# A change to a kernel

A Trainium2 kernel in raw Bass. Each change is traced through the code before it is run; then its result is given, and at the end why.

## The inputs

From the reference program:

~~~python
D_MODEL = 1024
BATCH = 1
SEQ = 256
DEPTH = 1
N_HEADS_A = 8
HEAD_DIM = 64
WIDTH_A = N_HEADS_A * HEAD_DIM
IDX_HEADS = 8
IDX_DIM = 64
TOPK_MAX = 256
N_HEADS_B = 8
WIDTH_B = N_HEADS_B * HEAD_DIM
N_BUCKETS = 32
MAX_DISTANCE = 128
PEER_HEADS = 8
N_KEYS = 128
N_EXPERTS = N_KEYS * N_KEYS
PEER_QDIM = 256
PEER_HALF = PEER_QDIM // 2
PEER_TOPK = 16
Q_BLOCK = 128
TOK_CHUNK = 128
EPS = 1e-6
IN_SPLIT_SIZES = (WIDTH_A, WIDTH_A, WIDTH_A,
                  IDX_HEADS * IDX_DIM, IDX_DIM, IDX_HEADS,
                  WIDTH_B, WIDTH_B, WIDTH_B,
                  D_MODEL, D_MODEL)
IN_WIDTH = 3 * WIDTH_A + IDX_HEADS * IDX_DIM + IDX_DIM + IDX_HEADS + 3 * WIDTH_B + 2 * D_MODEL
N_META = 16
NORM_EPS = 1e-6
SSM_WIDTH = D_MODEL // 2
SSM_GROUP = 16
SSM_GROUPS = SSM_WIDTH // SSM_GROUP
SSM_STATE = 64
ML_WIDTH = D_MODEL
ML_HEADS = 4
ML_HEAD_DIM = ML_WIDTH // ML_HEADS
ML_CHUNK = 64
ML_CONV = 4
ML_QKV_BLOCK = 4
PEER_NKEYS = 128
PEER_HALF_2 = PEER_QDIM // 2
def setup_inputs(seed=0):
    out = dict(first_inputs(seed))
    for name, value in second_inputs(seed + 1).items():
        if name != "x":
            out[name + "_2"] = value
    return out
def setup_inputs(seed=0):
    import zlib
    import numpy as np
    out = dict(_drawn_inputs(seed))
    spreads = {}
    factors = {'b_ada': 3.443,
     'norm1_g': 2.896,
     'norm2_g': 2.737,
     'ssm_a_re_2': 64.0,
     'ssm_a_im_2': 39.536,
     'ssm_log_dt_2': 43.128,
     'ssm_b_re_2': 52.456,
     'ssm_b_im_2': 51.352,
     'ssm_c_re_2': 52.552,
     'ssm_c_im_2': 50.632,
     'ssm_w_glu_2': 11.217,
     'ssm_b_glu_2': 191.916,
     'ml_conv_b_2': 3.104,
     'ml_norm_g_2': 4.787,
     'norm2_g_2': 5.036,
     'final_norm_g_2': 21.984,
     'ml_skip_2': 3.291}
    for name, (base, spread) in spreads.items():
        noise = np.random.default_rng([zlib.crc32(name.encode()), seed]).standard_normal(out[name].shape)
        drawn = base * np.exp(spread * noise) if base else spread * noise
        out[name] = __import__('jax').numpy.asarray(drawn.astype(out[name].dtype))
    for name, factor in factors.items():
        out[name] = (out[name] * factor).astype(out[name].dtype)
    return out
~~~

## The kernel

This version passes the check below. Parts that the changes do not touch are left out, as marked.

~~~python
import math
from contextlib import ExitStack
import numpy as np
import concourse.bass as bass
from concourse import mybir
F32 = mybir.dt.float32
I32 = mybir.dt.int32
U32 = mybir.dt.uint32
ALU = mybir.AluOpType
ACT = mybir.ActivationFunctionType
AX = mybir.AxisListType
P = 128
D = 1024
KD = D // P
# ... lines 15 to 26 left out
NKEYS = 128
EPS = 1e-6
S5G, S5C, S5N = 32, 16, 64
# ... lines 30 to 35 left out
GATHERED = 96
SHARED, SETS = 4, 2
FRONT = GATHERED + SHARED
SPREAD_END = GATHERED + SHARED * SETS
DENSE = TOK - SPREAD_END
PLACE_FROM = 42
SHARED_TOKENS_AFTER = (4, 8)
GATES_FROM = 52
# ... lines 44 to 50 stand in the diff
ADA_SLOTS = 8
# ... lines 52 to 59 left out
BUFFERS = 4
# ... lines 61 to 130 left out
        self.sem, self.base = sem, CREDIT
    def at(self, n):
        return n + self.base
    def advance(self, n):
        self.base += n
# ... lines 136 to 143 left out
    def then(self, ins):
        self(ins)
        self.wait()
class K:
    pass
def load(k, sp, n):
    what, at, unit, size = LOADS[n]
# ... lines 151 to 158 left out
def refill(k, sp, n, used, counts, after=None):
# ... lines 160 to 267 left out
def opening_inputs(k, vecs, row, rel, pt):
    nc, args = k.nc, k.args
    by_act, by_dve, squared, totalled = k.act_emptied, k.dve_emptied, k.sq_ready, k.extra_tile
    evac = copy_to(k, pt)
    with ExitStack() as ctx:
# ... lines 273 to 275 left out
        with nc.Block() as block:
# ... lines 277 to 375 left out
            def _(dve):
# ... lines 377 to 387 left out
                def scale(c):
                    nc.vector.tensor_tensor(sq[:, c, :], x[:, c, :], rs[:, 0, :], ALU.mult).then_inc(k.scaled.sem, 1)
                dve.wait_ge(k.x_dma, 16)
                for n in range(2):
                    part = slice(4 * n, 4 * n + 4)
# ... lines 393 to 415 left out
    for sig in (by_act, by_dve):
        sig.advance(NIN1 // 2)
    for sig in (k.scaled, k.weights_ready):
        sig.advance(KD)
    for sig in (k.act_step, k.rooted, k.inverted, k.probs_ready, k.qk_ready, totalled):
# ... lines 421 to 490 left out
def block1_attention(k, pt, v, kit, wi, bias0, bias1, yt):
# ... lines 492 to 496 left out
    with ExitStack() as ctx:
        sb = lambda n, s: ctx.enter_context(nc.sbuf_tensor(n, s, F32))
# ... lines 499 to 509 left out
        qk, mid, prob, flipped, copied, valued, done = (k.qk_ready, k.weights_ready, k.probs_ready, k.trans_ready,
# ... lines 511 to 726 left out
    for sig in (qk, mid, prob, flipped, copied, valued, done):
        sig.advance(n_items)
    for sig in (logit, idx):
        sig.advance(n_idx)
    for sig in (idx_relu, idx_used):
        sig.advance(2 * n_idx)
    for sig in (k.extra_tile, k.extra_out):
        sig.advance(EXTRA)
    k.at += EXTRA // 2
def merge1(k, pt, yt, merged):
    nc = k.nc
    with ExitStack() as ctx:
        part = ctx.enter_context(nc.sbuf_tensor("part", [P, 4, TOK], F32))
# ... lines 740 to 790 left out
def project_and_square(k, src, gate, sq, root, held=None, late=False):
    nc = k.nc
    added, squared, made = k.dve_emptied, k.sq_ready, k.tile_ready
    first_late = ADA_IN1 + LATE_MERGE
    with nc.Block() as block:
# ... lines 796 to 817 left out
        def _(dve):
            if held is not None:
                gain, inverse = held
# ... lines 821 to 825 left out
            for i in range(KD):
                x, ps = k.x[:, i, META:], k.bank[i % 7][:, 0:TOK]
                dve.wait_ge(made.sem, made.at(i + 1))
                if gate is None:
                    nc.vector.tensor_tensor(x, ps, x, ALU.add).then_inc(added.sem, 1)
                else:
                    nc.vector.scalar_tensor_tensor(x, ps, gate[:, i:i + 1], x, ALU.mult, ALU.add).then_inc(added.sem, 1)
# ... lines 833 to 844 left out
        def _(act):
            nc.scalar.activation(k.eps[:, 1:2], k.eps[:, 0:1], ACT.Sqrt)
            for i in range(KD):
# ... lines 848 to 851 left out
                act.wait_ge(added.sem, added.at(i + 1))
                nc.scalar.activation(sq[:, i, :], k.x[:, i, META:], ACT.Square).then_inc(squared.sem, 1)
            act.wait_ge(k.probs_ready.sem, k.probs_ready.at(1))
            nc.scalar.activation(root, k.bank[7][:, 0:TOK], ACT.Sqrt, bias=k.eps[:, 0:1], scale=1.0 / D)
    k.at += KD // 2
# ... lines 857 to 863 stand in the diff
    NP, NS = GATHERED, SPREAD_END
    S = P // SHARED
    NB = NKEYS
# ... lines 867 to 870 left out
    GROUP, BUF = 4, 4
    NGROUPS = DENSE // GROUP
    after = [GATES_FROM + g * (LAST_GATES - GATES_FROM) // (NGROUPS - 1) for g in range(NGROUPS)]
# ... lines 874 to 883 stand in the diff
        work = sb("work", [P, 4096])
        rows = sb("expert_rows", [P, BUFFERS, 2 * D])
        picked = sb("picked", [P, 3, P])
        index = sb("expert_index", [P, TT, P], I32)
        best_i = sb("best_index", [P, LISTS, PK], U32)
        pos = sb("top_pos", [P, HALF, PK], U32)
        whole = sb("picked_int", [P, P], I32)
        htok = sb("h_tokens", [P, D])
        tmp = sb("expert_act", [P, 3, DENSE])
# ... lines 893 to 897 left out
        placed = sb("shared_pairs", [P, 2, SHARED * SETS])
# ... lines 899 to 941 left out
        pick = picked[:, :, :].rearrange("p a t -> p (a t)")
        root1, root2 = pick[:, 0:TOK], tmp[:, :, :].rearrange("p a t -> p (a t)")[:, 0:TALL]
        msq = pick[:, TOK:].rearrange("p (k t) -> p k t", t=META)
        inv1, inv2, inv12 = k.choice[:, 2, :], htok[:, 0:TALL], htok[:, TALL:TALL + TOK]
        both = htok[:, TALL + TOK:TALL + TOK + KD]
        g1, g2 = k.vec("final_g"), k.vec("norm1_g_2")
# ... lines 948 to 953 stand in the diff
                def load_ahead(c):
                    if c < AHEAD:
                        sp.dma_start(ahead_tile(c), k.args["ut" + layer][AHEAD_UPS[c], :, :]).then_inc(k.ahead_loaded[c], 16)
                sp.dma_start(rows[:, BUFFERS - 1, :], k.args["dense"][DENSE_AT["keys" + layer], :, :]).then_inc(k.keys_dma, 16)
# ... lines 958 to 961 left out
                if last:
                    for c in range(0, KD, 2):
                        sp.wait_ge(k.recip_ready.sem, k.recip_ready.at(c + 2))
                        sp.dma_start(out[:, c:c + 2, :], k.h[:, c:c + 2, 0:TOK]).then_inc(k.out_dma, 16)
                    sp.wait_ge(k.out_dma, 16 * KD // 2)
            @block.gpsimd
# ... lines 968 to 974 stand in the diff
                        pool.wait_ge(k.listed.sem, k.listed.at(2))
# ... lines 976 to 982 stand in the diff
            @block.tensor
            def _(pe):
# ... lines 985 to 996 left out
                def score(m):
                    tt, q = m // 4, m % 4
                    if m == 0:
                        pe.wait_ge(k.keys_dma, 16 * int(layer))
# ... lines 1001 to 1011 left out
                def up(e):
                    if e in AHEAD_UPS:
                        i = AHEAD_UPS.index(e)
                        pe.wait_ge(k.ahead_loaded[i], 16 * int(layer))
# ... lines 1016 to 1151 left out
            def _(act):
# ... lines 1153 to 1156 left out
                def geld(e):
# ... lines 1158 to 1165 left out
                def weigh_hots(g):
                    act.wait_ge(k.hots.sem, k.hots.at(g + 1))
                    for q in range(GROUP):
                        t = SPREAD_END + g * GROUP + q
                        ins = nc.scalar.activation(first[:, g % BUF, q, :], first[:, g % BUF, q, :], ACT.Copy,
                                                   scale=k.choice[:, 2, t:t + 1])
# ... lines 1172 to 1240 left out
                def widen(m):
                    tokens = slice(GATHERED + SHARED * m, GATHERED + SHARED * (m + 1))
                    nc.scalar.activation(wide.rearrange("p (k a b) -> p k a b", k=KD, a=SHARED),
                                         k.h[:, :, tokens].unsqueeze(3).broadcast_to([P, KD, SHARED, S]), ACT.Copy)\
                        .then_inc(k.widened.sem, 1)
                def shared_tokens(m):
                    for n in range(2):
                        act.wait_ge(k.flipped.sem, k.flipped.at(2 * m + n + 5))
# ... lines 1249 to 1256 stand in the diff
                    if p == late + 5:
# ... lines 1258 to 1267 left out
                for n in range(2):
                    act.wait_ge(k.joined.sem, k.joined.at(4 * n + 4))
# ... lines 1270 to 1275 left out
                act.wait_ge(k.totalled.sem, k.totalled.at(1))
# ... lines 1277 to 1282 left out
                for i in range(KD):
                    act.wait_ge(k.joined.sem, k.joined.at(KD + i + 1))
# ... lines 1285 to 1289 left out
                act.wait_ge(k.totalled.sem, k.totalled.at(2 if last else 3))
# ... lines 1291 to 1295 left out
            def _(dve):
                ch = Chain(dve, k.dve_step)
                def turn(n):
                    ch(nc.vector.tensor_copy(extra[(n - 1) * Q:n * Q, :], acc[X, :]))
                    ch.wait()
                    if n < 3:
                        ch(nc.vector.memset(acc[X, :], 0.0))
                        ch(nc.vector.tensor_copy(htok[X, :], htok[n * Q:(n + 1) * Q, :]))
                        ch.wait()
                def dot(p):
                    u = rows[:, p % BUFFERS, 0:D]
                    dve.wait_ge(k.row_dma[p % BUFFERS], 16 * (k.rows_taken + p // BUFFERS + 1))
                    nc.vector.tensor_tensor_reduce(u, u, htok[:, :] if p < NP else htok_shared[(p - NP) // SHARED], 1.0, 0.0, ALU.mult, ALU.add,
                                                   dots[:, p:p + 1]).then_inc(k.dotted.sem, 1)
                def add(p):
                    dve.wait_ge(k.paired.sem, k.paired.at(p + 1))
                    if p:
                        dve.wait_ge(k.added.sem, k.added.at(p))
                    v, total = rows[:, p % BUFFERS, D:], acc[:, :] if p < NP else acc_shared[(p - NP) // SHARED]
                    if p in (NP, NP + SHARED):
                        ins = nc.vector.tensor_scalar(total, v, pcoef[:, p:p + 1], None, ALU.mult)
                    else:
# ... lines 1318 to 1329 stand in the diff
                            nc.vector.tensor_tensor(acc[T, :], acc[T, :], extra[T, :], ALU.add).then_inc(k.summed.sem, 1)
# ... lines 1331 to 1350 left out
                def select(tt, half):
# ... lines 1352 to 1404 left out
                    if half:
                        if tt:
                            dve.wait_ge(k.copied.sem, k.copied.at(3))
                            shared = k.choice[:, :, GATHERED:SPREAD_END]
                            nc.vector.scalar_tensor_tensor(shared[:, 1, :], shared[:, 0, :], float(NKEYS), shared[:, 1, :],
                                                           ALU.mult, ALU.add).then_inc(k.coded.sem, 1)
# ... lines 1411 to 1433 left out
                def one_hots(g):
                    dve.wait_ge(k.gated.sem, k.gated.at(g - BUF + 1))
                    dve.wait_ge(k.copied.sem, k.copied.at(3 if SPREAD_END + (g + 1) * GROUP <= P else 4))
# ... lines 1437 to 1441 left out
                def multiply(g):
                    e = after[g] + 1
                    a = A[:, 0:e, g * GROUP:(g + 1) * GROUP]
# ... lines 1445 to 1456 stand in the diff
                    for kk in range(KD):
                        nc.vector.scalar_tensor_tensor(k.h[:, kk, half], k.x[:, kk, META + tt * P:META + (tt + 1) * P],
                                                       gain[:, kk:kk + 1], inverse[:, half], ALU.mult, ALU.mult)\
# ... lines 1460 to 1473 left out
                for e in range(GATES_FROM, NB + 2):
                    for g in groups_after(e + 2):
# ... lines 1476 to 1490 stand in the diff
                    if gate is None:
# ... lines 1492 to 1494 left out
                    ins.then_inc(k.joined.sem, 1)
                def scale_out(cols, n, lead):
                    dve.wait_ge(k.rooted.sem, k.rooted.at(n if last else 2 * n - 1))
                    ch.then(nc.vector.reciprocal(inv1[:, cols], root1[:, cols]))
                    if last:
                        for kk in range(KD):
                            ins = nc.vector.scalar_tensor_tensor(k.h[:, kk, cols], real(kk, cols), gain_out[:, kk:kk + 1],
                                                                 inv1[:, cols], ALU.mult, ALU.mult)
                            if n == 2:
                                ins.then_inc(k.recip_ready.sem, 1)
                        return
                    dve.wait_ge(k.totalled.sem, k.totalled.at(2 * n))
# ... lines 1507 to 1513 left out
                    for kk in range(KD):
                        nc.vector.scalar_tensor_tensor(k.h[:, kk, META + cols.start:META + cols.stop], real(kk, cols),
                                                       both[:, kk:kk + 1], inv12[:, cols], ALU.mult, ALU.mult)
                        if lead:
                            ins = nc.vector.scalar_tensor_tensor(k.h[:, kk, 0:META], meta[:, kk, :], g2[:, kk:kk + 1],
                                                                 inv2[:, 0:META], ALU.mult, ALU.mult)
                            if kk == KD - 1:
                                ins.then_inc(k.front_scaled.sem, 1)
# ... lines 1522 to 1531 left out
                for i in range(KD):
# ... lines 1533 to 1538 left out
                    if not last and i:
                        dve.wait_ge(k.joined.sem, k.joined.at(KD + i))
                        nc.vector.tensor_tensor(sq[:, i - 1, back], real(i - 1, back), real(i - 1, back), ALU.mult)\
                            .then_inc(k.dense_squared.sem, 1)
                if not last:
                    dve.wait_ge(k.joined.sem, k.joined.at(2 * KD))
                    nc.vector.tensor_tensor(sq[:, KD - 1, back], real(KD - 1, back), real(KD - 1, back), ALU.mult)\
                        .then_inc(k.dense_squared.sem, 1)
# ... lines 1547 to 1549 left out
    for sig in {scaled, normed}:
# ... lines 1551 to 1555 left out
    for sig in (k.shifted, k.exped, k.chosen):
        sig.advance(TT)
    for sig in (k.hots, k.spread, k.gated, k.evicted, k.multiplied):
        sig.advance(NGROUPS)
    for sig in (k.pre, k.geld, k.w_used):
        sig.advance(NB)
    k.weighed.advance(len(mixed))
    for sig in (k.dotted, k.carried, k.paired, k.added):
        sig.advance(NS)
    k.widened.advance(SETS)
    for sig in (k.summed, k.pool_step, k.coded, k.placed):
# ... lines 1567 to 1573 left out
    if last:
        k.recip_ready.advance(KD)
# ... lines 1576 to 1587 stand in the diff
    HG = S5G // 2
    with ExitStack() as ctx:
        pw = ctx.enter_context(nc.sbuf_tensor(k.name("s5_pw"), [P, 4, S5G], F32))
        t2 = mixed[:, :, :].rearrange("p a n -> p (a n)").rearrange("p (g m) -> p g m", g=HG)
        with nc.Block() as block:
# ... lines 1593 to 1596 left out
            def _(pe):
                for j in range(NTILES):
# ... lines 1599 to 1611 left out
                        ins = nc.tensor.matmul(out, left, right, start=kk == 0, stop=kk == KD - 1)
# ... lines 1613 to 1620 stand in the diff
                        nc.scalar.activation(ux[:, j, :], k.bank[(j + EARLY_BANK) % BANKS][:, 0:TALL], ACT.Copy).then_inc(k.act_emptied.sem, 1)
# ... lines 1622 to 1624 left out
                    if j == 20:
                        act.wait_ge(k.qk_ready.sem, k.qk_ready.at(1))
                        b = s5_input_blocks(s5)
                        for r in range(2):
                            own, opposite = k.const[:, C_GRP][:, r:r + 1], s5.opposite[:, r:r + 1]
# ... lines 1630 to 1643 stand in the diff
                ch.then(pool.memset(cgrp[:, :, :, :], 0.0))
                pool.wait_ge(k.qk_ready.sem, k.qk_ready.at(1))
                for n in range(2):
                    for r in range(2):
                        nc.gpsimd.tensor_copy(cgrp[:, n, :, 48 * r:48 * r + S5C],
                                              cfold[:, n, :, :].rearrange("p (i r) c -> p i r c", r=2)[:, :, r, :])
# ... lines 1650 to 1701 stand in the diff
                ch.then(nc.vector.tensor_tensor(cfold[:, 0, :, :], cfold[:, 0, :, :], cfold[:, 1, :, :], ALU.subtract))
                ch.then(nc.vector.tensor_tensor(cfold[:, 1, :, :], cr, fi, ALU.mult))
                ch.then(nc.vector.tensor_tensor(cr, ci, fr, ALU.mult))
# ... lines 1705 to 1734 left out
                    n *= 2
# ... lines 1736 to 1743 stand in the diff
    return s5.bgrp[:, :, :, :].rearrange("p a j m -> p (a j m)").rearrange("p (r n c m) -> p r n c m", r=2, n=2, c=4)
def s5_branch(k, ux, mixed, zg, s5):
    nc = k.nc
    rad, rot, cgrp, z, tin = s5.rad, s5.rot, s5.cgrp, s5.z, s5.tin
# ... lines 1748 to 1756 left out
    result, gate = k.bank[6], k.bank[7][:, 0:TOK]
# ... lines 1758 to 1859 left out
    for sig in (bu, bused, scanned):
# ... lines 1861 to 1865 left out
    for sig in (k.extra_tile, k.extra_out):
# ... lines 1867 to 1871 left out
    at = [0]
# ... lines 1873 to 1889 left out
    ml.late = (spare[:, 0:TOK], spare[:, TOK:2 * TOK - P + META])
    ml.den = spare[:, 512:512 + 2 * MH * TT].rearrange("p (a h t) -> p a h t", a=2, h=MH)
    ml.root = spare[:, 544:544 + 3 * MH * TT].rearrange("p (a h t) -> p a h t", a=3, h=MH)
    after = ml.bd.rearrange("p m n -> p (m n)")
# ... lines 1894 to 1898 left out
    ml.weigh, low = [], 0
# ... lines 1900 to 2086 left out
    for sig in (rowed, flipped):
        sig.advance(2)
    for sig in (k.sq_ready, k.recip_ready, k.act_step):
# ... lines 2090 to 2103 left out
def mlstm_heads(k, zg, ml):
    nc = k.nc
    scored, masked, decayed, weighed, summed, used, valued = (k.qk_ready, k.recip_ready, k.act_emptied, k.weights_ready,
# ... lines 2107 to 2110 left out
    qkv, vn, sel, rows, wcol, floor, weigh, late, skipped, ht = (ml.qkv, ml.vn, ml.sel, ml.rows, ml.wcol, ml.floor, ml.weigh,
# ... lines 2112 to 2117 left out
    with nc.Block() as block:
# ... lines 2119 to 2123 left out
        def _(pe):
# ... lines 2125 to 2143 left out
            def turn(h):
                pe.wait_ge(scaled.sem, scaled.at(2 * h + 2))
                for o in range(2):
                    for tt in range(TT):
                        ins = nc.tensor.transpose(k.bank[(2, 3, 0, 1)[h]][:, o * TOK + tt * P:o * TOK + (tt + 1) * P],
                                                  hz[:, h, tt, o * P:(o + 1) * P], k.const[:, C_ID])
                ins.then_inc(turned.sem, 1)
# ... lines 2151 to 2169 left out
        def _(act):
            def scale(h):
# ... lines 2172 to 2193 left out
        def _(dve):
# ... lines 2195 to 2208 left out
            def gate(h):
# ... lines 2210 to 2220 left out
            def invert(h):
                dve.wait_ge(rooted.sem, rooted.at(h + 1))
                nc.vector.reciprocal(root[:, 2, h, :], root[:, 1, h, :]).then_inc(inverted.sem, 1)
# ... lines 2224 to 2241 left out
    for sig in (summed, used, valued, turned, rooted, inverted):
        sig.advance(MH)
    for sig in (masked, decayed, weighed):
        sig.advance(3 * MH)
    for sig in (gated, squared, scaled):
        sig.advance(2 * MH)
    k.pool_step.advance(1)
SIGNALS = ("w_used", "tile_ready", "act_emptied", "dve_emptied", "dve_step", "act_step", "pool_step", "sq_ready",
# ... lines 2250 to 2256 stand in the diff
    def name(n):
# ... lines 2258 to 2260 left out
    with ExitStack() as ctx:
        sb = lambda n, s, d=F32: ctx.enter_context(nc.sbuf_tensor(n, s, d))
        k.counters = {n: Signal(ctx.enter_context(nc.semaphore(n))) for n in SIGNALS + PEER_SIGNALS}
        (k.w_used, k.tile_ready, k.act_emptied, k.dve_emptied, k.dve_step, k.act_step, k.pool_step, k.sq_ready,
         k.recip_ready, k.qk_ready, k.weights_ready, k.probs_ready, k.trans_ready, k.ada_done, k.bias_rows, k.extra_tile, k.extra_out, k.squared, k.rooted, k.inverted,
         k.scaled, k.turned) = (k.counters[n] for n in SIGNALS)
# ... lines 2267 to 2281 stand in the diff
        k.x = sb("x", [P, KD, TALL])
# ... lines 2283 to 2290 left out
        k.mod = sb("mod", [P, 6 * KD])
        k.gain = sb("gain", [P, 2, KD])
        k.choice = sb("choice", [P, 3, TOK])
        def done(what):
            return stop == what
        def finish(src):
            with nc.Block() as block:
                @block.sync
                def _(sp):
                    sp.dma_start(out, src).then_inc(k.out_dma, 16)
                    sp.wait_ge(k.out_dma, 16)
# ... lines 2302 to 2308 left out
        with ExitStack() as ctx1:
            sb1 = lambda n, s: ctx1.enter_context(nc.sbuf_tensor(n, s, F32))
# ... lines 2311 to 2327 left out
            if done("att"):
                return finish(yt[:, :, :])
            merge1(k, pt, yt, merged)
# ... lines 2331 to 2337 stand in the diff
            return finish(k.h[:, :, META:])
        with ExitStack() as ctx1:
            sb1 = lambda n, s: ctx1.enter_context(nc.sbuf_tensor(n, s, F32))
            zg = sb1("z_gates", [P, 24, TOK])
            mixed = sb1("mixed", [P, KD, TOK])
# ... lines 2343 to 2355 stand in the diff
                    s5.bm = sb3("s5_b", [P, 4, 2 * S5N])
                    s5.opposite = sb3("s5_opposite", [P, 2])
                    s5.z = sb3("s5_z", [P, 2, TALL])
# ... lines 2359 to 2390 left out
def layout(a):
# ... lines 2392 to 2402 left out
    part = lambda i: w[:, o[i]:o[i + 1]]
# ... lines 2404 to 2407 left out
    for at, i in ((0, 4), (64, 4), (128, 5)):
# ... lines 2409 to 2460 left out
def kernel(**inputs):
# ... lines 2462 to 2465 left out
    args = {n: nc.dram_tensor(f"in_{n}", x.shape, F32, kind="ExternalInput").ap() for n, x in arrays.items()}
# ... lines 2467 to 2470 left out
~~~

## The check

Each version is built for the chip and then run in the instruction-level simulator with its race detector on. The run must end, and the outputs must be finite and agree with the reference within bounds. A version can fail by a data race, a semaphore race, a deadlock, NaN or inf, wrong values, a read of memory that it has not written, or a refusal by the build. The simulator fills memory that was never written with NaN and refuses most reads of bytes that still belong to an earlier tile. The race detector takes semaphore waits and drains, with what follows from them, as order. Queue order serves between TensorE's matmuls and transposes, except in the row-tile case below; on another engine it does not order a compute instruction's write after an earlier compute instruction's read, whatever the distance. It also counts as data races, when nothing orders them, two engines on one PSUM bank and 32-partition quadrant, reads included; two matmuls from different row tiles of one tiling mode into one bank and quadrant; and two Pool instructions in which different Q7 cores both read or both write the same 16 partitions, the cores being counted from each operand's start partition. A wait on an engine's compute instruction covers its earlier compute instructions. Most reads of SBUF or PSUM bytes last written under another tensor's name are refused, padding included.

## Change 1, to the kernel above

~~~diff
--- before.py
+++ after.py
@@ -44,7 +44,7 @@
 LAST_GATES = 125
 EARLY_TILES, EARLY_BANK = 4, 2
 EARLY_PAIRS, IN_SELECT = 24, 20
-PAIR_AT = (3, 5, 7, 9, 11, 13, 15, 17, 19, 22, 24, 26, 28, 30, 32, 34, 36, 38, 40, 42, 45, 46, 48, 50)
+PAIR_AT = (3, 5, 7, 9, 11, 13, 15, 17, 19, 22, 24, 26, 28, 30, 32, 34, 36, 38, 40, 42, 45, 47, 51, 53)
 EXP_AFTER = 40
 CHOICE_AFTER = (6, 50)
 ADA_TILES = 6 * KD
@@ -857,7 +857,7 @@
     k.probs_ready.advance(1)
     for sig in (added, squared, made):
         sig.advance(KD)
-def peer_layer(k, layer, gelu, gate, gain, shift, out=None):
+def peer_layer(k, layer, gelu, gate, gain, shift, out=None, s5=None):
     nc = k.nc
     T, X = slice(0, GATHERED), slice(GATHERED, P)
     Q = P - GATHERED
@@ -874,10 +874,14 @@
     groups_after = lambda e: [g for g in range(NGROUPS) if after[g] == e]
     filled = [GROUP * sum(1 for g in range(NGROUPS) if after[g] < e) for e in range(NB)]
     mixed = [e for e in range(NB) if filled[e]]
-    pairs_in = lambda e: range(EARLY_PAIRS + max(0, e - GATES_FROM) // 2, EARLY_PAIRS + max(0, e + 1 - GATES_FROM) // 2)
+    turn_at = GATES_FROM + 1 + 2 * (Q - EARLY_PAIRS)
+    def pairs_in(e):
+        if e <= GATES_FROM or (e - GATES_FROM) % 2 == 0 or e == turn_at:
+            return []
+        return [EARLY_PAIRS + (e - GATES_FROM) // 2 - (1 if e > turn_at else 0)]
     pair_after = lambda e: [p for p in range(EARLY_PAIRS) if PAIR_AT[p] == e] + list(pairs_in(e))
     scores_after = lambda n: [n // 4 - 1] if n % 4 == 1 and n > 1 else []
-    late = EARLY_PAIRS + (NB - GATES_FROM) // 2
+    late = EARLY_PAIRS + (NB - GATES_FROM) // 2 - 1
     with ExitStack() as ctx:
         sb = lambda n, s, d=F32: ctx.enter_context(nc.sbuf_tensor(k.name(n), s, d))
         A = sb("expert_coef", [P, NB, DENSE])
@@ -948,6 +952,8 @@
         meta = k.x[:, :, 0:META]
         early_squares = 2 if last else 3 + KD
         real = lambda i, cols: k.x[:, i, META + cols.start:META + cols.stop]
+        par = pick[:, 0:3 * S5G].rearrange("p (a g) -> p a g", a=3)
+        scratch = pick[:, 3 * S5G:9 * S5G].rearrange("p (a g) -> p a g", a=6)
         with nc.Block() as block:
             @block.sync
             def _(sp):
@@ -968,7 +974,20 @@
             def _(pool):
                 pool.memset(acc[:, :], 0.0).then_inc(k.pool_step.sem, 1)
                 pool.wait_ge(k.listed.sem, k.listed.at(1))
+                def weigh(e):
+                    t = filled[e]
+                    pool.wait_ge(k.geld.sem, k.geld.at(e + 1))
+                    pool.wait_ge(k.evicted.sem, k.evicted.at(t // GROUP))
+                    nc.gpsimd.tensor_tensor(A[:, e, 0:t], tmp[:, e % 3, 0:t], A[:, e, 0:t], ALU.mult)\
+                        .then_inc(k.weighed.sem, 1)
+                done = [0]
+                def weigh_to(e):
+                    while done[0] < len(mixed) and mixed[done[0]] < e:
+                        weigh(mixed[done[0]])
+                        done[0] += 1
                 for p in range(NS):
+                    if p - BUFFERS + 1 > EARLY_PAIRS:
+                        weigh_to(next((e for e in range(GATES_FROM, NB) if p - BUFFERS + 1 in pairs_in(e)), NB) if p - BUFFERS + 1 < late else NB)
                     if p == BUFFERS - 1:
                         pool.wait_ge(k.scored.sem, k.scored.at(8))
                     if p == NP:
@@ -976,7 +995,7 @@
                     if p >= BUFFERS:
                         pool.wait_ge(k.added.sem, k.added.at(p - BUFFERS + 1))
                     if p > late + 1:
-                        pool.wait_ge(k.w_used.sem, k.w_used.at(3 * (p - late - 1)))
+                        pool.wait_ge(k.w_used.sem, k.w_used.at(59 * (p - late - 1) // 20))
                     pool.indirect_dma_start(rows[:, p % BUFFERS, :], None, table,
                                             bass.IndirectOffsetOnAxis(pindex[:, p:p + 1], 0))\
                         .then_inc(k.row_dma[p % BUFFERS], 16)
@@ -1249,8 +1268,19 @@
                         nc.scalar.activation(htok_shared[m][:, n * 512:(n + 1) * 512], k.bank[2 * m + n][:, :], ACT.Copy)\
                             .then_inc(k.copied.sem, 1)
                 act.wait_ge(k.gated.sem, k.gated.at(NGROUPS))
+                act.wait_ge(k.weighed.sem, k.weighed.at(len(mixed)))
                 widen(0)
+                if s5 is not None:
+                    act.dma_start(par, k.args["s5_par"]).then_inc(k.s5_par_dma, 16)
                 for p in range(late, NS):
+                    if s5 is not None and p == late + 8:
+                        act.wait_ge(k.s5_par_dma, 16)
+                        nc.scalar.activation(scratch[:, 0, :], par[:, 2, :], ACT.Exp).then_inc(k.s5_stepped.sem, 1)
+                    if s5 is not None and p == late + 11:
+                        act.wait_ge(k.s5_angled.sem, k.s5_angled.at(1))
+                        nc.scalar.activation(s5.phs[:, 1, :], scratch[:, 2, :], ACT.Sin)
+                        nc.scalar.activation(scratch[:, 3, :], scratch[:, 2, :], ACT.Sin, scale=0.5)
+                        nc.scalar.activation(scratch[:, 1, :], scratch[:, 1, :], ACT.Tanh).then_inc(k.s5_turned.sem, 1)
                     if p == late + 3:
                         shared_tokens(0)
                         widen(1)
@@ -1318,12 +1348,12 @@
                         ins = nc.vector.scalar_tensor_tensor(total, v, pcoef[:, p:p + 1], total, ALU.mult, ALU.add)
                     ins.then_inc(k.added.sem, 1)
                 def pair(p):
-                    if p:
+                    if p and p != Q:
                         add(p - 1)
                     if p == 0:
                         dve.wait_ge(k.copied.sem, k.copied.at(2))
                         dve.wait_ge(k.pool_step.sem, k.pool_step.at(1))
-                    elif p % Q == 0 and p <= NP:
+                    elif p % Q == 0 and Q < p <= NP:
                         dve.wait_ge(k.added.sem, k.added.at(p))
                         turn(p // Q)
                         if p == NP:
@@ -1445,12 +1475,6 @@
                     dve.wait_ge(k.evicted.sem, k.evicted.at(g + 1))
                     nc.vector.tensor_tensor(a, k.bank[4 + g % 3][:, :].rearrange("p (q n) -> p n q", q=GROUP)[:, 0:e, :], a,
                                             ALU.mult).then_inc(k.multiplied.sem, 1)
-                def weigh(e):
-                    t = filled[e]
-                    dve.wait_ge(k.geld.sem, k.geld.at(e + 1))
-                    dve.wait_ge(k.evicted.sem, k.evicted.at(t // GROUP))
-                    nc.vector.tensor_tensor(A[:, e, 0:t], tmp[:, e % 3, 0:t], A[:, e, 0:t], ALU.mult)\
-                        .then_inc(k.weighed.sem, 1)
                 for tt in range(TT):
                     half = slice(tt * P, (tt + 1) * P)
                     ch.then(nc.vector.reciprocal(inverse[:, half], root[:, half]))
@@ -1476,15 +1500,66 @@
                         one_hots(g)
                     for g in groups_after(e - 2):
                         multiply(g)
-                    if e - 1 in mixed:
-                        weigh(e - 1)
+                    if e == turn_at:
+                        add(Q - 1)
+                        dve.wait_ge(k.added.sem, k.added.at(Q))
+                        turn(1)
                     for p in pairs_in(e) if e < NB else ():
                         pair(p)
                 dve.wait_ge(k.placed.sem, k.placed.at(1))
                 ch(nc.vector.tensor_copy(pgate[:, NP:], placed[:, 1, :]))
                 nc.vector.tensor_copy(pindex[:, NP:], placed[:, 0, :]).then_inc(k.listed.sem, 1)
+                step = lambda i: scratch[:, i, :]
+                def s5_angles():
+                    turn_of = 2 * math.pi
+                    p1 = float(np.float32(round(turn_of * 256) / 256))
+                    p2 = float(np.float32(round((turn_of - p1) * 2 ** 20) / 2 ** 20))
+                    p3 = float(np.float32(turn_of - p1 - p2))
+                    dve.wait_ge(k.s5_stepped.sem, k.s5_stepped.at(1))
+                    ch.then(nc.vector.tensor_tensor(step(1), par[:, 0, :], step(0), ALU.mult))
+                    ch.then(nc.vector.tensor_tensor(step(2), par[:, 1, :], step(0), ALU.mult))
+                    ch.then(nc.vector.tensor_scalar(step(3), step(2), 1 / turn_of, None, ALU.mult))
+                    ch.then(nc.vector.tensor_copy(whole[:, 0:S5G], step(3)))
+                    ch.then(nc.vector.tensor_copy(step(3), whole[:, 0:S5G]))
+                    for part in (p1, p2, p3):
+                        ch.then(nc.vector.scalar_tensor_tensor(step(2), step(3), -part, step(2), ALU.mult, ALU.add))
+                    for sign in (1.0, -1.0):
+                        ch.then(nc.vector.tensor_scalar(step(3), step(2), sign, math.pi, ALU.mult, ALU.is_gt))
+                        ch.then(nc.vector.scalar_tensor_tensor(step(2), step(3), -sign * turn_of, step(2), ALU.mult, ALU.add))
+                    ch.then(nc.vector.tensor_scalar(step(2), step(2), math.pi, -math.pi, ALU.min, ALU.max))
+                    nc.vector.tensor_scalar(step(1), step(1), 0.5, None, ALU.mult).then_inc(k.s5_angled.sem, 1)
+                def s5_rotation():
+                    dve.wait_ge(k.s5_turned.sem, k.s5_turned.at(1))
+                    ch.then(nc.vector.tensor_scalar(step(4), step(1), -1.0, 1.0, ALU.mult, ALU.add))
+                    ch.then(nc.vector.reciprocal(step(5), step(4)))
+                    ch.then(nc.vector.scalar_tensor_tensor(step(4), step(1), 2.0, step(5), ALU.mult, ALU.mult))
+                    ch.then(nc.vector.tensor_scalar(s5.rad[:, :], step(4), 1.0, None, ALU.add))
+                    ch.then(nc.vector.tensor_tensor(step(5), step(3), step(3), ALU.mult))
+                    ch.then(nc.vector.tensor_scalar(s5.phs[:, 0, :], step(5), -2.0, 1.0, ALU.mult, ALU.add))
+                    ch.then(nc.vector.tensor_tensor(step(4), step(4), s5.phs[:, 0, :], ALU.mult))
+                    ch.then(nc.vector.scalar_tensor_tensor(step(4), step(5), -2.0, step(4), ALU.mult, ALU.add))
+                    ch.then(nc.vector.tensor_tensor(step(5), s5.rad[:, :], s5.phs[:, 1, :], ALU.mult))
+                def s5_factors():
+                    ch.then(nc.vector.tensor_tensor(step(0), par[:, 0, :], par[:, 0, :], ALU.mult))
+                    ch.then(nc.vector.tensor_tensor(step(1), par[:, 1, :], par[:, 1, :], ALU.mult))
+                    ch.then(nc.vector.tensor_tensor(step(0), step(0), step(1), ALU.add))
+                    ch.then(nc.vector.reciprocal(step(1), step(0)))
+                    ch.then(nc.vector.tensor_tensor(step(2), step(4), par[:, 0, :], ALU.mult))
+                    ch.then(nc.vector.tensor_tensor(step(3), step(5), par[:, 1, :], ALU.mult))
+                    ch.then(nc.vector.tensor_tensor(step(2), step(2), step(3), ALU.add))
+                    ch.then(nc.vector.tensor_tensor(s5.fold[:, 0, :], step(2), step(1), ALU.mult))
+                    ch.then(nc.vector.tensor_tensor(step(2), step(5), par[:, 0, :], ALU.mult))
+                    ch.then(nc.vector.tensor_tensor(step(3), step(4), par[:, 1, :], ALU.mult))
+                    ch.then(nc.vector.tensor_tensor(step(2), step(2), step(3), ALU.subtract))
+                    ch.then(nc.vector.tensor_tensor(s5.fold[:, 1, :], step(2), step(1), ALU.mult))
                 for p in range(late, NS - 1):
                     pair(p)
+                    if s5 is not None and p == late + 9:
+                        s5_angles()
+                    if s5 is not None and p == late + 12:
+                        s5_rotation()
+                    if s5 is not None and p == late + 14:
+                        s5_factors()
                 add(NS - 2)
                 def join(i, cols, ps):
                     x = real(i, cols)
@@ -1576,12 +1651,15 @@
     else:
         k.inverted.advance(2)
         k.front_scaled.advance(1)
+    if s5 is not None:
+        for sig in (k.s5_stepped, k.s5_angled, k.s5_turned):
+            sig.advance(1)
         k.dense_squared.advance(KD)
     k.rows_taken += NS // BUFFERS
     k.at += NC2 + NR + NB
 def block2_inputs(k, ux, zg, mixed, s5):
     nc = k.nc
-    par, rad, phs, tmp, tmpi = s5.par, s5.rad, s5.phs, s5.tmp, s5.tmpi
+    phs = s5.phs
     cmat, cfold, rot, bm, cgrp = s5.cmat, s5.cfold, s5.rot, s5.bm, s5.cgrp
     re, im = slice(0, S5N), slice(S5N, 2 * S5N)
     NTILES, NUX, NFEATURE = 28, 12, 20
@@ -1613,8 +1691,6 @@
                     ins.then_inc(k.tile_ready.sem, 1)
             @block.scalar
             def _(act):
-                act.wait_ge(k.s5_dma, 48)
-                nc.scalar.activation(tmp[:, 0, :], par[:, 2, :], ACT.Exp).then_inc(k.recip_ready.sem, 1)
                 for j in range(NTILES):
                     act.wait_ge(k.tile_ready.sem, k.tile_ready.at(j + 1))
                     if j < NUX:
@@ -1630,14 +1706,8 @@
                             nc.scalar.activation(b[:, r, 0, :, :], s5.bm[:, :, :], ACT.Copy, scale=own)
                             nc.scalar.activation(b[:, r, 1, :, 0:S5N], s5.bm[:, :, S5N:], ACT.Copy, scale=own)
                             nc.scalar.activation(b[:, r, 1, :, S5N:], s5.bm[:, :, 0:S5N], ACT.Copy, scale=opposite)
-                    if j == 1:
-                        act.wait_ge(k.sq_ready.sem, k.sq_ready.at(1))
-                        nc.scalar.activation(phs[:, 1, :], tmp[:, 2, :], ACT.Sin).then_inc(k.recip_ready.sem, 1)
-                        nc.scalar.activation(tmp[:, 3, :], tmp[:, 2, :], ACT.Sin, scale=0.5).then_inc(k.recip_ready.sem, 1)
-                        nc.scalar.activation(tmp[:, 1, :], tmp[:, 1, :], ACT.Tanh).then_inc(k.recip_ready.sem, 1)
             @block.gpsimd
             def _(pool):
-                pool.dma_start(par[:, :, :], k.args["s5_par"]).then_inc(k.s5_dma, 16)
                 pool.dma_start(cmat[:, :, :, :], k.args["s5_c"]).then_inc(k.s5_dma, 16)
                 pool.dma_start(bm[:, :, :], k.args["s5_b"]).then_inc(k.s5_dma, 16)
                 ch = Chain(pool, k.pool_step)
@@ -1650,52 +1720,13 @@
             @block.vector
             def _(dve):
                 ch = Chain(dve, k.dve_step)
-                T = lambda i: tmp[:, i, :]
                 def masks():
                     ch(nc.vector.tensor_scalar(s5.opposite[:, :], k.const[:, C_GRP], -1.0, None, ALU.mult))
-                dve.wait_ge(k.s5_dma, 48)
-                dve.wait_ge(k.recip_ready.sem, k.recip_ready.at(1))
-                ch.then(nc.vector.tensor_tensor(T(1), par[:, 0, :], T(0), ALU.mult))
-                ch.then(nc.vector.tensor_tensor(T(2), par[:, 1, :], T(0), ALU.mult))
-                turn = 2 * math.pi
-                p1 = float(np.float32(round(turn * 256) / 256))
-                p2 = float(np.float32(round((turn - p1) * 2 ** 20) / 2 ** 20))
-                p3 = float(np.float32(turn - p1 - p2))
-                ch.then(nc.vector.tensor_scalar(T(3), T(2), 1 / turn, None, ALU.mult))
-                ch.then(nc.vector.tensor_copy(tmpi[:, :], T(3)))
-                ch.then(nc.vector.tensor_copy(T(3), tmpi[:, :]))
-                for part in (p1, p2, p3):
-                    ch.then(nc.vector.scalar_tensor_tensor(T(2), T(3), -part, T(2), ALU.mult, ALU.add))
-                for sign in (1.0, -1.0):
-                    ch.then(nc.vector.tensor_scalar(T(3), T(2), sign, math.pi, ALU.mult, ALU.is_gt))
-                    ch.then(nc.vector.scalar_tensor_tensor(T(2), T(3), -sign * turn, T(2), ALU.mult, ALU.add))
-                ch.then(nc.vector.tensor_scalar(T(2), T(2), math.pi, -math.pi, ALU.min, ALU.max))
-                nc.vector.tensor_scalar(T(1), T(1), 0.5, None, ALU.mult).then_inc(k.sq_ready.sem, 1)
                 masks()
-                dve.wait_ge(k.recip_ready.sem, k.recip_ready.at(4))
-                ch.then(nc.vector.tensor_scalar(T(4), T(1), -1.0, 1.0, ALU.mult, ALU.add))
-                ch.then(nc.vector.reciprocal(T(5), T(4)))
-                ch.then(nc.vector.scalar_tensor_tensor(T(4), T(1), 2.0, T(5), ALU.mult, ALU.mult))
-                ch.then(nc.vector.tensor_scalar(rad[:, :], T(4), 1.0, None, ALU.add))
-                ch.then(nc.vector.tensor_tensor(T(5), T(3), T(3), ALU.mult))
-                ch.then(nc.vector.tensor_scalar(phs[:, 0, :], T(5), -2.0, 1.0, ALU.mult, ALU.add))
-                ch.then(nc.vector.tensor_tensor(T(4), T(4), phs[:, 0, :], ALU.mult))
-                ch.then(nc.vector.scalar_tensor_tensor(T(4), T(5), -2.0, T(4), ALU.mult, ALU.add))
-                ch.then(nc.vector.tensor_tensor(T(5), rad[:, :], phs[:, 1, :], ALU.mult))
-                ch.then(nc.vector.tensor_tensor(T(0), par[:, 0, :], par[:, 0, :], ALU.mult))
-                ch.then(nc.vector.tensor_tensor(T(1), par[:, 1, :], par[:, 1, :], ALU.mult))
-                ch.then(nc.vector.tensor_tensor(T(0), T(0), T(1), ALU.add))
-                ch.then(nc.vector.reciprocal(T(1), T(0)))
-                ch.then(nc.vector.tensor_tensor(T(2), T(4), par[:, 0, :], ALU.mult))
-                ch.then(nc.vector.tensor_tensor(T(3), T(5), par[:, 1, :], ALU.mult))
-                ch.then(nc.vector.tensor_tensor(T(2), T(2), T(3), ALU.add))
-                ch.then(nc.vector.tensor_tensor(T(6), T(2), T(1), ALU.mult))
-                ch.then(nc.vector.tensor_tensor(T(2), T(5), par[:, 0, :], ALU.mult))
-                ch.then(nc.vector.tensor_tensor(T(3), T(4), par[:, 1, :], ALU.mult))
-                ch.then(nc.vector.tensor_tensor(T(2), T(2), T(3), ALU.subtract))
-                ch.then(nc.vector.tensor_tensor(T(7), T(2), T(1), ALU.mult))
-                fr = T(6).unsqueeze(2).broadcast_to([P, S5G, S5C])
-                fi = T(7).unsqueeze(2).broadcast_to([P, S5G, S5C])
+                dve.wait_ge(k.s5_dma, 32)
+                fold = lambda n: s5.fold[:, n, :]
+                fr = fold(0).unsqueeze(2).broadcast_to([P, S5G, S5C])
+                fi = fold(1).unsqueeze(2).broadcast_to([P, S5G, S5C])
                 cr, ci = cmat[:, 0, :, :], cmat[:, 1, :, :]
                 ch.then(nc.vector.tensor_tensor(cfold[:, 0, :, :], cr, fr, ALU.mult))
                 ch.then(nc.vector.tensor_tensor(cfold[:, 1, :, :], ci, fi, ALU.mult))
@@ -1736,8 +1767,6 @@
     k.at += NTILES // 2
     k.tile_ready.advance(NTILES)
     k.act_emptied.advance(NTILES)
-    k.recip_ready.advance(4)
-    k.sq_ready.advance(1)
     k.qk_ready.advance(1)
 GLU_BANKS, READY_TILES = (4, 5, 0, 1), 3
 def s5_input_blocks(s5):
@@ -2250,7 +2279,7 @@
            "recip_ready", "qk_ready", "weights_ready", "probs_ready", "trans_ready", "ada_done", "bias_rows", "extra_tile", "extra_out", "squared", "rooted", "inverted", "scaled", "turned")
 PEER_SIGNALS = ("scored", "keyed", "flipped", "copied", "shifted", "exped", "chosen", "hots", "gated", "evicted",
                 "multiplied", "spread", "pre", "geld", "weighed", "dotted", "carried", "paired", "added", "listed", "summed",
-                "joined", "landed", "totalled", "dense_squared", "coded", "placed", "widened", "front_scaled")
+                "joined", "landed", "totalled", "dense_squared", "coded", "placed", "widened", "front_scaled", "s5_stepped", "s5_angled", "s5_turned")
 def build(nc, args, out, stop=None):
     k = K()
     k.nc, k.args, k.at, k.loaded, k.rows_taken, k.names = nc, args, 0, 0, 0, {}
@@ -2267,15 +2296,16 @@
         (k.scored, k.keyed, k.flipped, k.copied, k.shifted, k.exped, k.chosen, k.hots, k.gated, k.evicted,
          k.multiplied, k.spread, k.pre, k.geld, k.weighed, k.dotted, k.carried, k.paired, k.added, k.listed, k.summed,
          k.joined, k.landed, k.totalled, k.dense_squared, k.coded, k.placed,
-          k.widened, k.front_scaled) = (k.counters[n] for n in PEER_SIGNALS)
+          k.widened, k.front_scaled,
+          k.s5_stepped, k.s5_angled, k.s5_turned) = (k.counters[n] for n in PEER_SIGNALS)
         k.w_loaded = [ctx.enter_context(nc.semaphore(f"w_loaded{i}")) for i in range(HALVES)]
         k.ada_loaded = [ctx.enter_context(nc.semaphore(f"ada_loaded{i}")) for i in range(ADA_SLOTS)]
         k.late_loaded = [ctx.enter_context(nc.semaphore(f"late_loaded{i}")) for i in range(LATE_SLOTS)]
         k.ada_more = [ctx.enter_context(nc.semaphore(f"ada_more{i}")) for i in range(ADA_SLOTS)]
         k.ahead_loaded = [ctx.enter_context(nc.semaphore(f"ahead_loaded{i}")) for i in range(AHEAD)]
         k.row_dma = [ctx.enter_context(nc.semaphore(f"row_dma{i}")) for i in range(BUFFERS)]
-        k.keys_dma, k.cond_dma, k.rel_dma, k.vec_dma, k.const_dma, k.x_dma, k.bias_dma, k.s5_dma, k.ml_dma, k.out_dma = (
-            ctx.enter_context(nc.semaphore(n)) for n in ("keys_dma", "cond_dma", "rel_dma", "vec_dma", "const_dma", "x_dma", "bias_dma", "s5_dma", "ml_dma", "out_dma"))
+        k.keys_dma, k.cond_dma, k.rel_dma, k.vec_dma, k.const_dma, k.x_dma, k.bias_dma, k.s5_dma, k.s5_par_dma, k.ml_dma, k.out_dma = (
+            ctx.enter_context(nc.semaphore(n)) for n in ("keys_dma", "cond_dma", "rel_dma", "vec_dma", "const_dma", "x_dma", "bias_dma", "s5_dma", "s5_par_dma", "ml_dma", "out_dma"))
         k.bank = [ctx.enter_context(nc.psum_tensor(f"bank{i}", [P, 512], F32)) for i in range(BANKS)]
         k.bias_dram = nc.dram_tensor("bias_rows", (P, HEADS, 3 * P), F32, kind="Internal").ap()
         k.ring = sb("ring", [P, HALVES, D])
@@ -2331,7 +2361,10 @@
             project_and_square(k, merged, k.mod[:, 2 * KD:3 * KD], yt, k.choice[:, 0, :], late=True)
         if done("mix1"):
             return finish(real)
-        peer_layer(k, "1", ACT.Gelu, k.mod[:, 5 * KD:6 * KD], k.gain[:, 1, :], k.mod[:, 3 * KD:4 * KD])
+        s5 = K()
+        s5.rad, s5.phs, s5.fold = (ctx.enter_context(nc.sbuf_tensor(n, sh, F32)) for n, sh in
+                                   (("s5_radius", [P, S5G]), ("s5_phase", [P, 2, S5G]), ("s5_factor", [P, 2, S5G])))
+        peer_layer(k, "1", ACT.Gelu, k.mod[:, 5 * KD:6 * KD], k.gain[:, 1, :], k.mod[:, 3 * KD:4 * KD], s5=s5)
         if done("peer1"):
             return finish(real)
         if done("norm2"):
@@ -2343,13 +2376,7 @@
             with ExitStack() as ctx2:
                 ux = ctx2.enter_context(nc.sbuf_tensor("ux", [P, 12, TALL], F32))
                 with ExitStack() as ctx3:
-                    s5 = K()
                     sb3 = lambda n, sh, d=F32: ctx3.enter_context(nc.sbuf_tensor(n, sh, d))
-                    s5.par = sb3("s5_par", [P, 3, S5G])
-                    s5.rad = sb3("s5_radius", [P, S5G])
-                    s5.phs = sb3("s5_phase", [P, 2, S5G])
-                    s5.tmp = sb3("s5_tmp", [P, 8, S5G])
-                    s5.tmpi = sb3("s5_tmpi", [P, S5G], I32)
                     s5.cmat = sb3("s5_c", [P, 2, S5G, S5C])
                     s5.cfold = sb3("s5_cfold", [P, 2, S5G, S5C])
                     s5.rot = sb3("s5_rot", [P, 2, S5G, TALL])
~~~

### Trace

1. The diff, hunk by hunk:
 - `PAIR_AT` moves its last three entries from 46, 48, 50 to 47, 51, 53.
 - `peer_layer` gains `s5`. `pairs_in`, `turn_at` and `late` change.
 - `par` and `scratch` become views of `pick`.
 - `weigh` moves from vector to gpsimd, inside the gather loop, and the `w_used` pacing changes.
 - Scalar waits for all of `weighed`, loads `s5_par`, and runs Exp, Sin, Sin, Tanh.
 - Vector does the first turn at `turn_at` and gains three s5 helpers.
 - The advances gain an `if s5` branch that takes in `dense_squared.advance(KD)`.
 - `block2_inputs` loses the moved arithmetic; its `s5_dma` goal falls from 48 to 32.
 - Four semaphores are new. `rad`, `phs` and `fold` become outer tensors.

2. Pair numbering. `Q` = 128-96 = 32, so `turn_at` = 52+1+16 = 69. `pairs_in(53)` = [24], `pairs_in(55)` = [25], `pairs_in(67)` = [31], `pairs_in(69)` = [], `pairs_in(71)` = [32], `pairs_in(127)` = [60]. `late` = 24+38-1 = 61. Each pair from 24 to 60 appears once and the late loop starts at 61. Index 53 also holds pair 23 through `PAIR_AT`; `pair_after(53)` is [23, 24], in order.

3. Is an add lost or repeated at the turn? `pair(32)` skips `add(31)` by `p != Q`; `e == turn_at` calls `add(Q - 1)`, waits `added` 32 and runs `turn(1)`. The `elif` excludes p = 32 and keeps 64 and 96. `turn(1)` ends in `ch.wait()`, so `dot(32)` sees the new `htok`. Counts stay in step.

4. Pool `weigh`: do its bytes meet `multiply`? `filled[e]` counts groups with `after[g] < e`; `multiply(g)` covers rows 0 to `after[g]`. For one group, the weighed rows lie above `after[g]` and the multiplied rows at or below, so the regions are disjoint. The operands are SBUF, as the Trainium skill's PSUM page requires of GpSimd. `geld` and `evicted` are waited for as before. Vector no longer needs the result by its own order: scalar now waits `weighed.at(len(mixed))` before the late work, and later uses of `tmp` as `root2` come behind that.

5. Does gathering deadlock with weighing? At p = 28, p-3 = 25 belongs to e = 55, so 53 and 54 are weighed before `added` 25. At p = 29, 55 and 56. At p = 35, 32 maps to 71, so 67 to 70 are weighed after `added` 31, which comes from `pair(31)` at 67. Row 35 is used by `pair(35)` at e = 77. `weigh(70)` needs only `geld` 71 and groups with `after` below 70, whose one-hots vector issues by e = 67. Vector waits on Pool only through `row_dma`, three rows ahead, so no cycle closes there.

6. The last weighings: p = 63 weighs through 126, since 60 is in `pairs_in(127)`; it then waits `added` 60 and `w_used` 59*1//20 = 2. Only p = 64 weighs 127. Could TensorE need weighed 75 before its second `w_used`? That would hang. The TensorE lines for the down pass are left out. If each down waits for its own expert, experts 0 and 1 are unmixed (the first mixed is 53) and need nothing from Pool. The printed lines do not close a cycle; this stays the open risk. At p = 103 the goal is 59*41//20 = 120, below 128.

7. The moved early pairs: vector's issue points for pairs 20 to 23 are left out. `pair(23)` needs `paired` 23, which follows pair 22 at scalar index 51. At 53, `pair(24)` adds pair 23 first, and its `one_hots` for 55 waits a trivially low `gated`. No printed cycle.

8. The aliasing: `par` is columns 0 to 95 of `pick`, `scratch` 96 to 287. `root1` is 0 to 255 and `msq` 256 to 383, so `step(5)` overlaps `msq` in 256 to 287. Is `msq` filled before the s5 helpers finish? Its writer is left out. The helpers finish by p = 75, and the visible norm waits on `joined` come after `add(NS - 2)`. A fill in that final phase is ordered behind vector's s5 work by scalar's waits on `dotted`. Earlier picks in `picked` precede `gated`, which scalar waits on before the DMA. No printed line shows a conflict.

9. s5 ordering. Scalar waits `s5_par_dma` 16, runs Exp and raises `s5_stepped`; vector waits it at late+9. The final angle write raises `s5_angled` after chained steps, and scalar reads `scratch` 2 and 1 behind it. Tanh raises `s5_turned`, covering both Sins, before the rotation. Is the interleave circular? Scalar at late+8 precedes the vector wait after `pair(late+9)`; scalar at late+11 needs angles that come after late+9; the rotation follows `pair(late+12)`, whose `add(late+11)` needs scalar past its Tanh. All forward.

10. Values: the arithmetic is carried over operation by operation; T(6) and T(7) become `fold`. Slots 2 and 3 are overwritten only after `s5_turned`, so Sin's input and the half-angle are safe. `whole` is int32, as `tmpi` was, and is written before it is read.

11. Counters: layer 1 is the call with `s5` and, having no `out`, takes the non-last path, so `dense_squared.advance(KD)` still happens where needed. Each new signal rises once and advances by 1. In `block2_inputs` the removed rises of `recip_ready` and `sq_ready` go with their advances; two DMAs remain, making 32.

12. Names and space: `rad`, `phs` and `fold` take 128+256+256 = 640 bytes per partition for longer. The total cannot be formed. They are written in layer 1 under the names read later, with the block end between. The printed remainder of `block2_inputs` uses neither `T` nor `par`.

13. Weighing. The riskiest change is Pool weighing behind gathers, held by rows running three pairs ahead and the early weights needing no mixed expert. The scratch lifetime is ordered by the s5 signals and `dotted`. A hang at p = 63 through unseen TensorE waits is the main doubt, followed by the `msq` overlap. The forecast is a pass.

Verdict before the run: it passes the check (chance of passing: 69 in 100).

### Result

The version passed the check. It also gave the right result on a Trainium2 chip.

## Why change 1 passed

A near version failed with a data race:

~~~text
RaceCondition: Single-core race (core 0)
WRITE(expert_act_0) without proper synchronization with prior op READ(expert_act_0) which is Pool instruction #151, but this WRITE is only synchronized with Pool instructions through #148.
Prior Instruction I-3109 :  PL TensorTensor wait:S[evicted]>=46 out=[dt.float32@expert_coef_0_set+19152:[[19456, 128], [1, 152]]] in=[dt.float32@expert_act_0_set:[[456, 128], [1, 152]], dt.float32@expert_coef_0_set+19152:[[19456, 128], [1, 152]]] op=AluOpType.mult  update:S[weighed]++1
[cut]
~~~

From that version to this one:

~~~diff
--- before.py
+++ after.py
@@ -1269,10 +1269,11 @@
                             .then_inc(k.copied.sem, 1)
                 act.wait_ge(k.gated.sem, k.gated.at(NGROUPS))
+                act.wait_ge(k.weighed.sem, k.weighed.at(len(mixed)))
                 widen(0)
                 if s5 is not None:
-                    act.dma_start(par, k.args["s5_par"]).then_inc(k.s5_dma, 16)
+                    act.dma_start(par, k.args["s5_par"]).then_inc(k.s5_par_dma, 16)
                 for p in range(late, NS):
                     if s5 is not None and p == late + 8:
-                        act.wait_ge(k.s5_dma, 16)
+                        act.wait_ge(k.s5_par_dma, 16)
                         nc.scalar.activation(scratch[:, 0, :], par[:, 2, :], ACT.Exp).then_inc(k.s5_stepped.sem, 1)
                     if s5 is not None and p == late + 11:
@@ -1723,5 +1724,5 @@
                     ch(nc.vector.tensor_scalar(s5.opposite[:, :], k.const[:, C_GRP], -1.0, None, ALU.mult))
                 masks()
-                dve.wait_ge(k.s5_dma, 48)
+                dve.wait_ge(k.s5_dma, 32)
                 fold = lambda n: s5.fold[:, n, :]
                 fr = fold(0).unsqueeze(2).broadcast_to([P, S5G, S5C])
@@ -2304,6 +2305,6 @@
         k.ahead_loaded = [ctx.enter_context(nc.semaphore(f"ahead_loaded{i}")) for i in range(AHEAD)]
         k.row_dma = [ctx.enter_context(nc.semaphore(f"row_dma{i}")) for i in range(BUFFERS)]
-        k.keys_dma, k.cond_dma, k.rel_dma, k.vec_dma, k.const_dma, k.x_dma, k.bias_dma, k.s5_dma, k.ml_dma, k.out_dma = (
-            ctx.enter_context(nc.semaphore(n)) for n in ("keys_dma", "cond_dma", "rel_dma", "vec_dma", "const_dma", "x_dma", "bias_dma", "s5_dma", "ml_dma", "out_dma"))
+        k.keys_dma, k.cond_dma, k.rel_dma, k.vec_dma, k.const_dma, k.x_dma, k.bias_dma, k.s5_dma, k.s5_par_dma, k.ml_dma, k.out_dma = (
+            ctx.enter_context(nc.semaphore(n)) for n in ("keys_dma", "cond_dma", "rel_dma", "vec_dma", "const_dma", "x_dma", "bias_dma", "s5_dma", "s5_par_dma", "ml_dma", "out_dma"))
         k.bank = [ctx.enter_context(nc.psum_tensor(f"bank{i}", [P, 512], F32)) for i in range(BANKS)]
         k.bias_dram = nc.dram_tensor("bias_rows", (P, HEADS, 3 * P), F32, kind="Internal").ap()
~~~

The change moves `weigh` to gpsimd, where it reads `tmp` (`expert_act`) between the gathers. Later code reuses those bytes: `root2` is a view of `tmp`, `[:, 0:TALL]`. When vector weighed, a wait on any later vector compute instruction covered that read; such a wait does not by itself cover a Pool read.

The line that does so is `act.wait_ge(k.weighed.sem, k.weighed.at(len(mixed)))`, before `widen(0)` and the late loop. `len(mixed)` is 75, experts 53 to 127, so the wait covers the last Pool read.

The near version lacks that line. Its message gives a WRITE to `expert_act_0` against a Pool TensorTensor read. The `expert_coef_0` offset 19152 is 126*152, so the reader is `weigh(126)`, slot 126 % 3 = 0; its wait for 46 on `evicted` fits all 38 groups if the base `CREDIT`, whose value is left out, is 8. The write was ordered only through Pool instruction #148, not #151. The writer is cut from the message; a write into `root2` would fit, but those lines are left out.

The rule comes from the message: a write needs a wait that covers the earlier read on another engine. The `s5_dma` split is a second difference, and no message concerns it.

The trace in hindsight. Step 4 decided it: it names the `weighed.at(len(mixed))` wait and the later use of `tmp` as `root2`. Step 13 then put the risk elsewhere.

Step 4 says `filled[e]` "counts groups"; it counts `GROUP` times that, so tokens. Step 5 says vector waits on Pool "only through `row_dma`"; `pair(0)` also waits on `pool_step`, which Pool's memset raises.

Steps 6, 7, 8 and 9 rested partly on left-out lines: the down pass, the early pairs, the writer of `msq`, and what raises `paired`. The passing run and the chip run settle the hang at p = 63. The simulator pass settles the `msq` overlap for the checker.

To carry over. When reads of a scratch tile move to another engine, find every later reuse of those bytes through a view, and check that a wait or an explicit drain that covers the last of the moved reads comes before it.
